# A change to a kernel

A Trainium2 kernel in raw Bass. Each change is traced through the code before it is run; then its result is given, and at the end why.

## The inputs

From the reference program:

~~~python
D_MODEL = 1024
BATCH = 1
SEQ = 512
DEPTH = 2
HEAD_DIM = 64
BLOCK = 128
ROPE_THETA = 10000.0
EPS = 1e-6
FOX_HEADS = 8
DSA_HEADS = 8
IDX_HEADS = 4
IDX_DIM = 64
DSA_TOPK_MAX = 256
RET_HEADS = 8
SWA_Q_HEADS = 8
SWA_KV_HEADS = 2
SWA_WINDOW = 128
N_BRANCH = 4
BRANCH_WIDTH = 8 * HEAD_DIM
D_FF = 2816
CONV_WIDTH = 3
COL_SIZES = (
    FOX_HEADS * HEAD_DIM, FOX_HEADS * HEAD_DIM, FOX_HEADS * HEAD_DIM, FOX_HEADS,
    DSA_HEADS * HEAD_DIM, HEAD_DIM, HEAD_DIM, IDX_HEADS * IDX_DIM, IDX_DIM, IDX_HEADS,
    RET_HEADS * HEAD_DIM, RET_HEADS * HEAD_DIM, RET_HEADS * HEAD_DIM, RET_HEADS * HEAD_DIM,
    SWA_Q_HEADS * HEAD_DIM, SWA_KV_HEADS * HEAD_DIM, SWA_KV_HEADS * HEAD_DIM,
    N_BRANCH * D_MODEL,
)
N_IN = sum(COL_SIZES)
DEPTH_2 = 1
GRID_W = 64
CTX_LEN = 256
MIX_W = D_MODEL
F_GROUPS = 4
F_DIM = D_MODEL // 8
FOURIER_W = F_GROUPS * F_DIM
GDN_HEADS = 4
GDN_DK = D_MODEL // 8
GDN_DV = D_MODEL // 8
QK_W = GDN_HEADS * GDN_DK
V_W = GDN_HEADS * GDN_DV
def setup_inputs(seed=0):
    out = dict(first_inputs(seed))
    for name, value in second_inputs(seed + 1).items():
        if name != "x":
            out[name + "_2"] = value
    return out
def setup_inputs(seed=0):
    import zlib
    import numpy as np
    out = dict(_drawn_inputs(seed))
    spreads = {}
    factors = {'ret_norm': 4.931,
     'attn_sinks': 35.136,
     'conv_b': 4.493,
     'ctx_2': 4.5,
     'c_ctx_2': 8.0,
     'g_gdn_2': 2.889,
     'forget_bias': 34.28,
     'ffn_norm': 3.412}
    for name, (base, spread) in spreads.items():
        noise = np.random.default_rng([zlib.crc32(name.encode()), seed]).standard_normal(out[name].shape)
        drawn = base * np.exp(spread * noise) if base else spread * noise
        out[name] = __import__('jax').numpy.asarray(drawn.astype(out[name].dtype))
    for name, factor in factors.items():
        out[name] = (out[name] * factor).astype(out[name].dtype)
    return out
~~~

## The kernel

This version passes the check below. Parts that the changes do not touch are left out, as marked.

~~~python
from contextlib import ExitStack
import numpy as np
import concourse.bass as bass
from concourse import mybir
F32 = mybir.dt.float32
F32R = mybir.dt.float32r
ALU = mybir.AluOpType
ACT = mybir.ActivationFunctionType
AX_X = mybir.AxisListType.X
P = 128
D_MODEL, SEQ, DEPTH = 1024, 512, 2
KC = D_MODEL // P
TB = SEQ // P
HEAD_DIM, HEADS, IDX_HEADS, N_BRANCH = 64, 8, 4, 4
PAIRS = HEADS // 2
D_FF = 2816
FC = D_FF // P
# ... lines 18 to 33 left out
GH, GD, CHUNK = 4, 128, 64
XB = (SEQ + CTX) // P
# ... lines 36 to 42 left out
MERGE_ITEM = (0, 0, 3, 3)
ADA_ITEM = (1, 2, 4)
SLOTS = 6
HI_SLOTS = 3
FFN_ITEMS = 3 * FC
HIDDEN_OPEN = 2
OPEN = 1
BANKS = 2
PV_LAG, TR_LAG = 3, 2
STEPS = 2 * TB
GATES_FIRST = {"A": 0, "B": 5, "D": 5}
# ... lines 54 to 56 left out
DECAY_ITEM = 6
# ... lines 58 to 72 left out
class Plan:
    def __init__(self):
        self.item_base, self.out_base, self.slot_base, self.bank_base, self.items = {}, {}, {}, {}, {}
        for table in (LAYER, TAIL):
            n = m = 0
            slot, bank = [0] * SLOTS, [0] * BANKS
# ... lines 79 to 91 left out
        self.slack, done = {}, {}
# ... lines 93 to 101 left out
    def item(self, name, layer, turn, j):
        return layer * self.layer_items + turn * self.items[name] + (self.item_base[name] + j)
    def slot_free(self, name, layer, turn, j, later):
        return self.result(name, layer, turn, 0) + (OPEN - self.slack[name, j, later])
    def done(self, name, layer, turn, j):
        return self.result(name, layer, turn, j) + (OPEN + 1)
    def landed(self, name, layer, turn, j):
        s = j % SLOTS
        per = len(range(s, self.items[name], SLOTS))
        return s, (layer * (16 * self.layer_slot[s]) + turn * (16 * per)
                   + 16 * (self.slot_base[name][s] + j // SLOTS + 1))
# ... lines 113 to 119 left out
PLAN = Plan()
# ... lines 121 to 124 left out
    at = 0
# ... lines 126 to 137 left out
CONST_N = sum(CONSTS.values())
def build_program(nc, x_in, stream, small_in, const_in, ctx_in, out):
    with ExitStack() as ctx:
# ... lines 141 to 144 left out
        def sem(name):
            return ctx.enter_context(nc.semaphore(name))
        xT = sb("xT", [P, KC, SEQ])
        hT = sb("hT", [P, KC, SEQ])
        wide = sb("wide", [P, 58, SEQ])
        gates = wide[:, 0:32, :]
        yT = wide[:, 32:48, :]
        ring = sb("ring", [P, SLOTS, KC * P])
        small = sb("small_sb", [P, SMALL_N])
        const = sb("const_sb", [P, CONST_N])
# ... lines 155 to 158 left out
        swapped, swapped_sin = wide[:, 56, :], wide[:, 57, :]
        def same_place(name, at, shape, dtype=F32R):
            return nc.alloc_sbuf_tensor_at(f"{name}_{at}_as_{dtype}", shape, dtype, offset=place[name] + at * SEQ * 4)
        hT_lo = same_place("hT", 0, [P, KC, SEQ])
        ring_lo = same_place("ring", 0, [P, SLOTS, KC * P])
# ... lines 164 to 166 left out
        ring_hi = same_place("wide", 52, [P, HI_SLOTS, KC * P])
# ... lines 168 to 187 left out
        cos, sin, ident, causal, before, tri, barred, upto, chunk_ones, levels = (
            const[:, CONST_AT[k]:CONST_AT[k] + CONSTS[k]] for k in CONSTS)
# ... lines 190 to 211 left out
        def over_rope(n):
# ... lines 213 to 215 left out
            return const[:, at:at + n]
        SC = 2 * XB * GH
        abt = over_rope(XB * 16)
        zz, gg, beta, half_beta, gcum, egc, ed, bs, bg, eqs = (over_rope(SC) for _ in range(10))
# ... lines 220 to 224 left out
        osum, oscale = over_rope(TB * GH), over_rope(TB * GH)
        minus_half = sb("minus_half", [P, 8 * XB])
# ... lines 227 to 229 left out
        dense = psum("dense", [P, BANKS, SEQ])
        scores = psum("scores", [P, 2, SEQ])
        turned = psum("turned", [P, 2, SEQ])
        O = psum("O", [P, SEQ])
        Yt = psum("Yt", [P, SEQ])
        side_a, side_b = (probs[:, 0, :], Y[:]), (probs[:, 1, :], gC[:])
        grid_in = (swapped, swapped_sin)
        s_x, s_small, s_const = sem("x_landed"), sem("small_landed"), sem("const_landed")
        landed = [sem(f"item_landed{s}") for s in range(SLOTS)]
        dense_done = sem("dense_done")
        evacuated = [sem(f"dense_evacuated{b}") for b in range(BANKS)]
        s_init = sem("init_done")
        squared, square_used, norm_root, norm_inv, h_ready = (
            sem("squared"), sem("square_used"), sem("norm_root"), sem("norm_inv"), sem("h_ready"))
        swap_ready, swap_mul, rope_done = sem("swap_ready"), sem("swap_mul"), sem("rope_done")
        f_dve, f_act, f_bcast, f_copied = (sem("f_dve"), sem("f_act"), sem("f_bcast"), sem("f_copied"))
        dots_ready, relu_ready, score_step, topk_step = (
            sem("dots_ready"), sem("relu_ready"), sem("score_step"), sem("topk_step"))
        scores_ready, logits_ready, negmax_ready, probs_ready, turned_ready, turned_copied, pv_done = (
            sem("scores_ready"), sem("logits_ready"), sem("negmax_ready"), sem("probs_ready"),
            sem("turned_ready"), sem("turned_copied"), sem("pv_done"))
        settled = sem("wait_taken")
        biased = sem("scores_biased")
        y_sum, y_inv, y_norm, y_turned, y_stored = (
            sem("y_sum"), sem("y_inv"), sem("y_norm"), sem("y_turned"), sem("y_stored"))
        st_ready, st_decayed, rv_done, gc_tanh = (
            sem("st_ready"), sem("st_decayed"), sem("rv_done"), sem("gc_tanh"))
        gn_step, gn_pow, yc_norm, yc_turned, yc_stored = (
            sem("gn_step"), sem("gn_pow"), sem("yc_norm"), sem("yc_turned"), sem("yc_stored"))
        merge_add, masks_ready = sem("merge_add"), sem("masks_ready")
        s_io, cond_step, mod_step, h_scaled, x_added = (
            sem("ctx_landed_out_stored"), sem("cond_step"), sem("mod_step"), sem("h_scaled"), sem("x_added"))
        ab_step, ab_act, ab_sums, l2_squared, l2_used, l2_sums, l2_var, l2_ready = (
            sem("ab_step"), sem("ab_act"), sem("ab_sums"), sem("l2_squared"), sem("l2_used"), sem("l2_sums"),
            sem("l2_var"), sem("l2_ready"))
        cq_taps, cq_tanh, cq_done, cq_conv, z_tanh, z_done = (
            sem("cq_taps"), sem("cq_tanh"), sem("cq_done"), sem("cq_conv"), sem("z_tanh"), sem("z_done"))
        v_turned, v_stored, k_turned, k_scaled, kh_turned, kh_stored = (
            sem("v_turned"), sem("v_stored"), sem("k_turned"), sem("k_scaled"), sem("kh_turned"), sem("kh_stored"))
        two = lambda name: (sem(name + "_fwd"), sem(name + "_bwd"))
        u_row, u_diff, u_decay, u_kk, u_a, u_qk, u_x, u_xt, u_attn, u_t0, u_t, u_tt, u_ttc = (
            two(n) for n in ("u_row", "u_diff", "u_decay", "u_kk", "u_a", "u_qk", "u_x", "u_xt", "u_attn", "u_t0",
                             "u_t", "u_tt", "u_ttc"))
        u_as, u_z, u_zc, u_upd, u_lvl, u_kv, u_wu, u_w, u_u = (
# ... lines 274 to 283 stand in the diff
        ATT = ("A", "B", "D")
        ROPES = 4 + 4 + 1 + 4 + 8
        ROPE_BASE = {"pre": 0, "B": 4, "Dkv": 8, "D": 9, "C": 13}
        DOTS = (TB - 1) * IDX_HEADS
        TOPK_ROUNDS = TOPK // 8
        assert 2 * TOPK_ROUNDS == PAIRS * STEPS
        TOPK_STEPS = 2 * TOPK_ROUNDS * (TB - 1) + 2 * (TB - 1) + 1
# ... lines 291 to 312 left out
        def per_head(cols):
            return cols.unsqueeze(2).broadcast_to((cols.shape[0], GH, GD))
# ... lines 315 to 323 left out
        def seen(n, i=-1):
            return 2 * (n - FIRST_L) + i + 1
# ... lines 326 to 331 stand in the diff
            return QK_SCALE if name == "D" else 1.0
        @block.sync
        def _(sp):
            for freed in (dense_done, swap_mul, rope_done, y_stored, yc_stored, yc_norm, up_gate,
                          merge_add, cq_done, z_done, weights_used, *evacuated):
                sp.sem_inc(freed, OPEN)
# ... lines 338 to 340 left out
            sp.dma_start(const[:], const_in).then_inc(s_const, 16)
            def load(name, l, c, later=False):
                for j in range(PLAN.items[name]):
                    s, _ = PLAN.landed(name, l, c, j)
                    at = sp.snap(PLAN.item(name, l, c, j))
                    free = sp.snap(PLAN.slot_free(name, l, c, j, later))
                    if name in ("C", "merge"):
                        decays = sp.snap(l * PAIRS + (c + OPEN if name == "C" else PAIRS + OPEN))
# ... lines 349 to 351 left out
                    sp.wait_ge(dense_done, free)
                    sp.dma_start(ring[:, s:s + 1, :], stream[bass.ds(at, 1)].rearrange("a p n -> p a n")
                                 ).then_inc(landed[s], 16)
# ... lines 355 to 361 left out
            for name, turns, items, _ in TAIL:
                if name == "qkv":
                    sp.wait_ge(dense_done, PLAN.done("down", DEPTH - 1, 1, 3))
# ... lines 365 to 375 left out
        def _(pe):
# ... lines 377 to 383 left out
            def part(name, l, c, j, out_j, k, token_major=False, cols=P):
                s, b = j % SLOTS, out_j % BANKS
                if k == 0:
                    open_bank(name, l, c, out_j)
                    pe.wait_ge(landed[s], PLAN.landed(name, l, c, j)[1])
# ... lines 389 to 396 left out
                if k == KC - 1:
                    last.then_inc(dense_done, 1)
            def product(name, l, c, j, token_major=False, cols=P):
                for k in range(KC):
                    part(name, l, c, j, j, k, token_major, cols)
            def gate_parts(name, l, c, first, done, n):
                for m in range(done, done + n):
                    part(name, l, c, first + m // KC, first + m // KC, m % KC)
            def norm_stats(name, l, number, n=SEQ):
                b = open_bank(name, l, 0, 0)
                for k in range(KC):
# ... lines 408 to 410 left out
                    last.then_inc(square_used if k < KC - 1 else dense_done, 1)
            def three_passes(b, w_lo, w_hi, x_lo, x_hi, first, final):
                nc.tensor.matmul(dense[:, b, :], w_hi, x_hi, start=first, stop=False)
# ... lines 414 to 420 stand in the diff
                        for k in range(KC):
# ... lines 422 to 432 stand in the diff
                            item, m = divmod(j * FC + k, KC)
                            if m == 0:
                                pe.wait_ge(weights_lo, weights_no(name, l, c, item) + 1)
# ... lines 436 to 442 stand in the diff
                        last.then_inc(dense_done, 1)
            def pre(l):
                pe.wait_ge(s_const, 16)
                pe.wait_ge(masks_ready, l + 1)
                for k in range(KC):
                    pe.wait_ge(h_ready, l * (2 * KC) + (k + 1))
                    part("pre", l, 0, 0, 0, k, token_major=True, cols=TOK_COLS)
# ... lines 450 to 452 left out
                for h in range(HEADS):
                    if h >= 2:
                        pe.wait_ge(f_copied, l * HEADS + (h - 1))
                    for j in range(TB):
# ... lines 457 to 461 left out
                pe.wait_ge(rope_done, rope_no("pre", l, 0, 3) + OPEN)
# ... lines 463 to 473 left out
            def attention(name, l, c):
# ... lines 475 to 486 left out
                done = GATES_FIRST[name]
                gate_parts(name, l, c, first_gate, 0, done)
                if name != "A":
                    pe.wait_ge(rope_done, rope_no(name, l, c) + (OPEN + 1))
# ... lines 491 to 542 left out
            def retention(l, c):
# ... lines 544 to 547 left out
                done = 0
# ... lines 549 to 579 left out
            with pe.Fori(0, DEPTH) as l:
# ... lines 581 to 596 left out
                with pe.Fori(0, KC) as d:
                    for n in range(N_BRANCH):
                        b = open_bank("merge", l, d, n)
                        s, count = PLAN.landed("merge", l, d, MERGE_ITEM[n])
# ... lines 601 to 606 left out
                        if n < ADA_T:
                            s, count = PLAN.landed("merge", l, d, ADA_ITEM[n])
# ... lines 609 to 836 left out
            for t in range(TB):
                pe.wait_ge(p_dve, P_MEANS + t + 1)
# ... lines 839 to 845 stand in the diff
            with pe.Fori(0, KC // 2) as c:
                for j in range(2):
                    b = open_bank("out2", L, c, j)
                    pe.wait_ge(landed[j], PLAN.landed("out2", L, c, j)[1])
                    for k in range(KC):
                        last = nc.tensor.matmul(dense[:, b, :], ring[:, j, k * P:(k + 1) * P], yT[:, k, :],
                                                start=(k == 0), stop=(k == KC - 1))
                    last.then_inc(dense_done, 1)
            norm_stats("norm3", L, N_3)
            norm_stats("norm4", L, N_4)
            up("up2", L)
            down("down2", L)
            norm_stats("norm5", L, N_5)
        @block.scalar
        def _(act):
            def result_in(name, l, c, j):
                act.wait_ge(dense_done, PLAN.done(name, l, c, j))
# ... lines 863 to 873 left out
            def swap(name, l, c, j, r):
                b, _ = result_in(name, l, c, j)
                act.wait_ge(swap_mul, r + OPEN)
# ... lines 877 to 880 left out
            def copy(name, l, c, j, dst, scale=1.0, cols=P, blocks=TB):
                b, _ = result_in(name, l, c, j)
# ... lines 883 to 887 left out
                nc.scalar.activation(dst, src, ACT.Copy, scale=scale).then_inc(evacuated[b], 1)
            def gate(name, l, c, j, g):
                at = act.snap(gate_index(name, c) + g)
                b, _ = result_in(name, l, c, j)
# ... lines 892 to 958 left out
            def retention(l, c):
# ... lines 960 to 963 left out
                b, _ = result_in("C", l, c, 3)
# ... lines 965 to 972 left out
            with act.Fori(0, DEPTH) as l:
# ... lines 974 to 986 left out
                with act.Fori(0, FC // 2) as c:
                    for half in range(2):
                        F = act.snap(l * FC + c * 2 + half)
                        act.wait_ge(hidden_ready, F + (HIDDEN_OPEN - 1))
                        for j in range(2):
                            b, _ = result_in("up", l, c, 2 * half + j)
# ... lines 993 to 997 left out
                        _, held = PLAN.bank("up", l, c, 2 * half)
# ... lines 999 to 1009 left out
            with act.Fori(0, 4) as c3:
                for third in range(3):
# ... lines 1012 to 1014 left out
                    for j, (lo, n) in enumerate(((0, SEQ), (SEQ, CTX))):
                        b, _ = result_in("qkv", L, c3, 2 * third + j)
# ... lines 1017 to 1023 left out
                    nc.scalar.activation(tanh, cv[:, bass.ds(c, 1), :], ACT.Tanh, scale=0.5).then_inc(cq_tanh, 1)
            with act.Fori(0, 4) as c:
                b, _ = result_in("uz", L, c, 0)
                settle(act)
                nc.scalar.activation(yT[:, bass.ds(c, 1), :], dense[:, b:b + 1, :], ACT.Copy).then_inc(evacuated[b], 1)
                act.wait_ge(z_done, c + OPEN)
                b, _ = result_in("uz", L, c, 1)
# ... lines 1031 to 1040 left out
            for cc in range(8):
                if cc >= 2:
                    act.wait_ge(l2_used, cc - 1)
                sq = (probs, probsT)[cc % 2][:].rearrange("p a n -> p (a n)")
                nc.scalar.activation(sq[:, 0:XB * P], cv[:, cc, :], ACT.Square).then_inc(l2_squared, 1)
            for r in range(2):
                b, _ = result_in("four", L, 0, r)
                nc.scalar.activation((wc, ws)[r], dense[:, b, :], ACT.Copy, scale=FFT_SCALE).then_inc(evacuated[b], 1)
# ... lines 1049 to 1058 left out
            for t in range(XB):
                act.wait_ge(v_turned, t + 1)
                nc.scalar.activation(vtok[:, t, :], bankB[t % 2], ACT.Copy).then_inc(v_stored, 1)
            for t in range(XB):
                act.wait_ge(kh_turned, t + 1)
                nc.scalar.activation(khT[:, t, :], bankC[t % 2], ACT.Copy).then_inc(kh_stored, 1)
            for n in range(UNITS):
# ... lines 1066 to 1069 left out
                if isl:
                    for d in range(2):
                        act.wait_ge(u_xt[d], n - FIRST_L + 1)
                        nc.scalar.activation(W2["attnT"][d], bankC[d], ACT.Copy).then_inc(u_attn[d], 1)
                for d in range(2):
                    act.wait_ge(u_tt[d], n + 1)
                    nc.scalar.activation(W2["TT"][d], bankB[d], ACT.Copy).then_inc(u_ttc[d], 1)
                for lev in range(1, LEVELS):
                    for d in range(2):
                        act.wait_ge(u_z[d], n * (LEVELS - 1) + lev)
                        nc.scalar.activation(W2["Z"][d], bankB[d], ACT.Copy).then_inc(u_zc[d], 1)
                for d in range(2):
                    act.wait_ge(u_wu[d], n + 1)
                    nc.scalar.activation(W2["wT"][d], bankA[d], ACT.Copy).then_inc(u_w[d], 1)
            for t in range(TB):
                d = int(t < 2)
                act.wait_ge(c_o3[d], 4)
                nc.scalar.activation(SQ4[t], o2[t], ACT.Square).then_inc(p_sq, 1)
            with act.Fori(0, KC // 2) as c:
                for j in range(2):
                    at = act.snap(c * 2 + j)
                    b, _ = result_in("out2", L, c, j)
                    settle(act)
                    nc.scalar.activation(hT[:, bass.ds(at, 1), :], dense[:, b:b + 1, :], ACT.Copy
                                         ).then_inc(evacuated[b], 1)
# ... lines 1095 to 1118 stand in the diff
            with act.Fori(0, 2) as c:
                for j in range(4):
                    at = act.snap(c * 4 + j)
                    b, _ = result_in("down2", L, c, j)
                    settle(act)
                    nc.scalar.activation(hT[:, bass.ds(at, 1), :], dense[:, b:b + 1, :], ACT.Copy, scale=0.5
# ... lines 1125 to 1127 left out
        def _(dve):
            def result_in(name, l, c, j):
                dve.wait_ge(dense_done, PLAN.done(name, l, c, j))
                return PLAN.bank(name, l, c, j)
            def norm(name, l, number, gain, dst, src=xT, n=SEQ, sem=h_ready):
# ... lines 1133 to 1135 left out
                dve.wait_ge(norm_root, number + 1)
                nc.vector.reciprocal(Y[:, 0:n], gC[:, 0:n]).then_inc(norm_inv, 1)
                dve.wait_ge(norm_inv, number + 1)
# ... lines 1139 to 1149 stand in the diff
                        dve.wait_ge(h_ready, ready + (k + 1))
                        nc.vector.tensor_copy(hT_hi[:, k, :], hT[:, k, :]).then_inc(h_hi, 1)
                    if k % 2:
# ... lines 1153 to 1160 stand in the diff
                here = bass.ds(f, 1)
                dve.wait_ge(up_gate, done + OPEN)
                nc.vector.tensor_tensor(hidden[:, here, :], probsT[:, 1:2, :], other[half].rearrange("p (a n) -> p a n", a=1),
                                        ALU.mult).then_inc(hidden_ready, 1)
                dve.wait_ge(hidden_ready, done + HIDDEN_OPEN)
                nc.vector.tensor_copy(hidden_hi[:, here, :], hidden[:, here, :]).then_inc(hidden_hi_ready, 1)
# ... lines 1167 to 1188 stand in the diff
                nc.vector.tensor_tensor(dst, dense[:, b, :], cos, ALU.mult).then_inc(evacuated[b], 1)
                dve.wait_ge(evacuated[b], held + 1)
                dve.wait_ge(swap_mul, r + (OPEN + 1))
                nc.vector.tensor_tensor(dst, dst, swapped_sin[:], ALU.add).then_inc(rope_done, 1)
            def pre(l):
                b, held = PLAN.bank("pre", l, 0, 0)
                dve.wait_ge(evacuated[b], held + 1)
                z = logf[:, 0, :].rearrange("p (t h) -> p t h", t=TB)
                at = dve.snap(l * HEADS + SMALL["forget_bias"])
                bias = small[:, bass.ds(at, HEADS)].unsqueeze(1).broadcast_to((P, TB, HEADS))
# ... lines 1199 to 1204 left out
                nc.vector.scalar_tensor_tensor(out=logf[:, 3, :], in0=logf[:, 0, :], scalar=0.0,
                                               in1=logf[:, 2, :], op0=ALU.min, op1=ALU.subtract).then_inc(f_dve, 1)
# ... lines 1207 to 1234 left out
            def topk_part(l, c, s):
                for i in range(1, TB):
                    work = sel[:, SEL + i, 0:(i + 1) * P]
                    dve.wait_ge(topk_step, l * TOPK_STEPS + c * (STEPS * (TB - 1)) + (TB + s * (TB - 1) + i - (TB - 1)))
# ... lines 1239 to 1244 left out
            def topk_mask(l):
                dve.wait_ge(topk_step, (l + 1) * TOPK_STEPS - (TB - 1))
# ... lines 1247 to 1297 left out
            def retention(l, c):
# ... lines 1299 to 1305 left out
                slot, count = PLAN.landed("C", l, c, DECAY_ITEM)
# ... lines 1307 to 1320 left out
                nc.vector.tensor_tensor(by_head(Y), by_head(O), bcast(mean), ALU.subtract).then_inc(gn_step, 1)
# ... lines 1322 to 1346 left out
            nc.vector.memset(minus_half[:], -0.5).then_inc(s_init, 1)
# ... lines 1348 to 1354 left out
            with dve.Fori(0, DEPTH) as l:
# ... lines 1356 to 1358 left out
                nc.vector.tensor_copy(masks[:], const[:, at:at + 3 * P]).then_inc(masks_ready, 1)
# ... lines 1360 to 1370 left out
                for b in range(BANKS):
                    dve.wait_ge(evacuated[b], held_before("merge", l, b))
                settle(dve)
                with dve.Fori(0, KC) as d:
                    for n in range(N_BRANCH):
                        b, held = result_in("merge", l, d, n)
                        g = dve.snap(d + KC * n)
                        tmp = hT[:, bass.ds(d, 1), :] if n == 0 else (Y if n % 2 else gC)[:].rearrange("p (a n) -> p a n", a=1)
                        nc.vector.scalar_tensor_tensor(out=tmp, in0=gates[:, bass.ds(g, 1), :], scalar=1.0,
# ... lines 1380 to 1382 left out
                        if n:
                            dve.wait_ge(merge_add, l * (3 * KC) + d * 3 + (n - 1 + OPEN))
                            nc.vector.tensor_tensor(hT[:, bass.ds(d, 1), :], hT[:, bass.ds(d, 1), :], tmp, ALU.add
                                                    ).then_inc(merge_add, 1)
                bias = small[:, bass.ds(l * ADA_L + SMALL["b_ada"], ADA_L)].unsqueeze(2).broadcast_to((P, ADA_L, 2))
                nc.vector.tensor_tensor(mod[:, bass.ds(l * (2 * ADA_L), 2 * ADA_L)].rearrange("p (s w) -> p s w", w=2),
                                        Yt[:, 0:2 * ADA_L].rearrange("p (s w) -> p s w", w=2), bias, ALU.add
                                        ).then_inc(mod_step, 1)
                with dve.Fori(0, KC // 2) as c:
                    for j in range(2):
                        b, held = result_in("out", l, c, j)
# ... lines 1394 to 1401 stand in the diff
                with dve.Fori(0, FC // 2) as c:
                    for half in range(2):
# ... lines 1404 to 1410 stand in the diff
                                u = (side_a, side_b)[j][half][:, shift:SEQ]
                                nc.vector.scalar_tensor_tensor(out=u, in0=dense[:, b, 0:SEQ - shift],
                                                               scalar=small[:, bass.ds(at + tap, 1)], in1=u,
                                                               op0=ALU.mult, op1=ALU.add).then_inc(done, 1)
# ... lines 1415 to 1423 left out
                def add_down(c, j):
                    b, held = result_in("down", l, c, j)
# ... lines 1426 to 1432 stand in the diff
            m4 = mod[:].rearrange("p (s k w) -> p s k w", s=6, w=2)
            dve.wait_ge(mod_step, DEPTH)
# ... lines 1435 to 1451 left out
            norm("normX", L, N_X, lambda k: gain[:, 1, k:k + 1], hctx, src=xc, n=CTX, sem=h_scaled)
            shifted(N_X, hctx, 0, 1, CTX, 0)
            norm("normL", L, N_L, lambda k: gain[:, 0, k:k + 1], hx, sem=h_scaled)
# ... lines 1455 to 1484 left out
            dve.wait_ge(evacuated[0], PLAN.bank("ab", L, 0, 0)[1] + 1)
# ... lines 1486 to 1502 left out
            dve.wait_ge(l2_sums, 1)
# ... lines 1504 to 1527 left out
            for n in range(UNITS):
# ... lines 1529 to 1559 left out
                for d, b in both:
                    dve.wait_ge(u_t0[d], n + 1)
                    nc.vector.tensor_tensor(heads(W2["T"][d]), ident.unsqueeze(1).broadcast_to((P, GH, P)),
                                            heads(W2["A_level"][d]), ALU.subtract).then_inc(u_t[d], 1)
                for lev in range(1, LEVELS):
                    for d, b in both:
# ... lines 1566 to 1568 left out
                        nc.vector.tensor_tensor(W2["TT"][d], W2["TT"][d], bankC[d], ALU.subtract).then_inc(u_lvl[d], 1)
# ... lines 1570 to 1595 left out
                                                    ).then_inc(c_o2[d], 1)
            for t in range(TB):
                dve.wait_ge(p_sq, t + 1)
# ... lines 1599 to 1615 stand in the diff
            norm("norm4", L, N_4, lambda k: gain[:, 3, k:k + 1], hT, sem=h_scaled)
            shifted(N_4, hT, 3, 0, SEQ, 2 * KC)
# ... lines 1618 to 1621 left out
            with dve.Fori(0, FC // 2) as c:
                for half in range(2):
                    f = dve.snap(c * 2 + half)
                    b, held = result_in("up2", L, c, 2 * half + 1)
                    at = dve.snap(f * 9 + SMALL["dwc"])
                    dve.wait_ge(taps, f + (2 * DEPTH * FC + 1))
                    dve.wait_ge(evacuated[b], held + 1)
                    for m, (dy, dx) in enumerate(others):
                        r0, r1, c0, c1 = max(0, -dy), rows8 - max(0, dy), max(0, -dx), GRID_W - max(0, dx)
                        u = grid(side_b[half])[:, r0:r1, c0:c1]
                        v = grid(grid_in[half])[:, r0 + dy:r1 + dy, c0 + dx:c1 + dx]
                        if m:
                            dve.wait_ge(conv_step, f * 8 + (2 * DEPTH * FC + m))
                        nc.vector.scalar_tensor_tensor(out=u, in0=v,
                                                       scalar=small[:, bass.ds(at + (3 * (dy + 1) + dx + 1), 1)],
                                                       in1=u, op0=ALU.mult, op1=ALU.add
                                                       ).then_inc(conv_step, 1)
                    dve.wait_ge(up_tanh, f + (DEPTH * FC + 1))
                    nc.vector.scalar_tensor_tensor(out=probsT[:, 1, :], in0=probsT[:, 0, :], scalar=1.0,
# ... lines 1641 to 1648 stand in the diff
        def _(pool):
            def swap_sin(r):
# ... lines 1651 to 1678 stand in the diff
                with pool.Fori(0, ROPES - 2 * PAIRS) as r:
                    swap_sin(l * ROPES + r)
                with pool.Fori(0, PAIRS) as c:
                    R = pool.snap(l * PAIRS + c)
# ... lines 1683 to 1685 left out
                    nc.gpsimd.tensor_tensor(inv_std[:], var[:], halves[:], ALU.pow).then_inc(gn_pow, 1)
                ffn("up", l)
            pool.wait_ge(l2_var, 1)
            nc.gpsimd.tensor_tensor(l2s[:], l2v[:], minus_half[:], ALU.pow).then_inc(l2_ready, 1)
            pool.wait_ge(kh_stored, XB)
            for n in range(UNITS):
# ... lines 1692 to 1710 left out
                if n >= 4:
# ... lines 1712 to 1715 left out
                            pool.wait_ge(c_o2[1 - d], seen(7 - n, 1))
                            nc.gpsimd.tensor_tensor(o2[b][hs, :], o2[b][hs, :], W2["oscan"][d][hs, :], ALU.add
                                                    ).then_inc(c_o3[d], 1)
# ... lines 1719 to 1725 stand in the diff
def _columns():
    sizes = dict(qA=512, kA=512, vA=512, fA=8, qB=512, kB=64, vB=64, qI=256, kI=64, wI=4, qC=512, kC=512,
                 vC=512, gC=512, qD=512, kD=128, vD=128, gates=4096)
    return dict(zip(sizes, np.cumsum([0] + list(sizes.values()))[:-1].tolist()))
AT = _columns()
def _layer_items(a, l):
# ... lines 1732 to 1759 left out
    down = np.concatenate([_blocks(a["w_down"][l][:, d * P:(d + 1) * P]) for d in range(KC)], 1)
# ... lines 1761 to 1769 left out
def _tail_items(a):
# ... lines 1771 to 1781 left out
    at = np.arange(SEQ)
# ... lines 1783 to 1789 left out
    down = np.concatenate([_blocks(w_down[:, d * P:(d + 1) * P]) for d in range(KC)], 1)
# ... lines 1791 to 1802 left out
    half = HEAD_DIM // 2
# ... lines 1804 to 1852 left out
~~~

## The check

Each version is built for the chip and then run in the instruction-level simulator with its race detector on. The run must end, and the outputs must be finite and agree with the reference within bounds. A version can fail by a data race, a semaphore race, a deadlock, NaN or inf, wrong values, a read of memory that it has not written, or a refusal by the build. The simulator fills memory that was never written with NaN and refuses most reads of bytes that still belong to an earlier tile.

## Change 1, to the kernel above

~~~diff
--- before.py
+++ after.py
@@ -274,10 +274,11 @@
             two(n) for n in ("u_as", "u_z", "u_zc", "u_upd", "u_lvl", "u_kv", "u_wu", "u_w", "u_u"))
         c_ws, c_v, c_sd, c_s, c_oi, c_o1, c_o2, c_o3 = (
             two(n) for n in ("c_ws", "c_v", "c_sd", "c_s", "c_oi", "c_o1", "c_o2", "c_o3"))
-        p_sq, p_dve, p_pow, p_turned = (sem(n) for n in ("p_sq", "p_dve", "p_pow", "p_turned"))
+        p_sq, p_dve = (sem(n) for n in ("p_sq", "p_dve"))
         P_SUMS, P_MEANS, P_SCALED, P_GATED = TB, TB + 1, 2 * TB + 1, 3 * TB + 1
-        weights_hi, weights_lo, weights_used, hidden_hi_ready, hidden_lo_ready, h_hi, h_lo_even, h_lo_odd = (
-            sem(n) for n in ("weights_hi", "weights_lo", "weights_used", "hidden_hi_ready", "hidden_lo_ready",
+        hi_landed = [sem(f"hi_landed{s}") for s in range(HI_SLOTS)]
+        weights_lo, weights_used, hidden_hi_ready, hidden_lo_ready, h_hi, h_lo_even, h_lo_odd = (
+            sem(n) for n in ("weights_lo", "weights_used", "hidden_hi_ready", "hidden_lo_ready",
                              "h_hi", "h_lo_even", "h_lo_odd"))
         taps, conv_step, up_tanh, up_gate, hidden_ready = (
             sem("taps"), sem("conv_step"), sem("up_tanh"), sem("up_gate"), sem("hidden_ready"))
@@ -326,6 +327,8 @@
         block = ctx.enter_context(nc.Block())
         def weights_no(name, l, c, j):
             return l * FFN_ITEMS + (c * 4 + j if name.startswith("up") else c * (FC // 2) + (j + 2 * FC))
+        def hi_slot(name, c, j):
+            return weights_no(name, 0, c, j) % HI_SLOTS
         def settle(eng):
             eng.sem_inc(settled, 1)
         def softmax_scores(name):
@@ -414,7 +417,7 @@
                 nc.tensor.matmul(dense[:, b, :], w_hi, x_lo, start=False, stop=False)
                 return nc.tensor.matmul(dense[:, b, :], w_lo, x_hi, start=False, stop=final)
             def up(name, l):
-                with pe.Fori(0, FC // 2) as c:
+                for c in range(FC // 2):
                     for j in range(4):
                         b = open_bank(name, l, c, j)
                         pe.wait_ge(weights_lo, weights_no(name, l, c, j) + 1)
@@ -422,11 +425,11 @@
                             cols = slice(k * P, (k + 1) * P)
                             if j == 0:
                                 pe.wait_ge(h_lo_odd if k % 2 else h_lo_even, l * (KC // 2) + (k // 2 + 1))
-                            last = three_passes(b, ring_lo[:, j, cols], ring_hi[:, j % 2, cols], hT_lo[:, k, :],
+                            last = three_passes(b, ring_lo[:, j, cols], ring_hi[:, hi_slot(name, c, j), cols], hT_lo[:, k, :],
                                                 hT_hi[:, k, :], k == 0, k == KC - 1)
                         last.then_inc(dense_done, 1)
             def down(name, l):
-                with pe.Fori(0, 2) as c:
+                for c in range(2):
                     for j in range(4):
                         b = open_bank(name, l, c, j)
                         for k in range(FC):
@@ -436,7 +439,7 @@
                             if j == 0 and k in (0, FC - 2, FC - 1):
                                 pe.wait_ge(hidden_lo_ready, l * FC + max(k + 1, FC - 2))
                             cols = slice(m * P, (m + 1) * P)
-                            last = three_passes(b, ring_lo[:, item % SLOTS, cols], ring_hi[:, item % HI_SLOTS, cols],
+                            last = three_passes(b, ring_lo[:, item % SLOTS, cols], ring_hi[:, hi_slot(name, c, item), cols],
                                                 hidden_lo[:, k, :], hidden_hi[:, k, :], k == 0, k == FC - 1)
                             if m == KC - 1 and item < FC // 2 - 1:
                                 last.then_inc(weights_used, 1)
@@ -839,7 +842,7 @@
                 for h in range(GH):
                     last = nc.tensor.transpose((bankA + bankB)[t][:, h * P:(h + 1) * P], o2[t][:, h * P:(h + 1) * P],
                                                ident)
-                last.then_inc(p_turned, 1)
+                last.then_inc(l2_sums, 1)
             pe.wait_ge(p_dve, P_GATED)
             evac_wait("four", L, 0, 13)
             settle(pe)
@@ -1095,24 +1098,18 @@
             norm("norm3", L, N_3, hT)
             act.wait_ge(x_added, KC)
             norm("norm4", L, N_4)
-            def up_split(c, j):
-                slot, count = PLAN.landed("up2", L, c + j // 2, (j + 2) % 4)
-                act.wait_ge(landed[slot], count)
-                nc.scalar.activation(ring_hi[:, j % 2, :], ring[:, slot, :], ACT.Copy).then_inc(weights_hi, 1)
             with act.Fori(0, FC // 2) as c:
                 for half in range(2):
                     f = act.snap(c * 2 + half)
                     act.wait_ge(hidden_ready, f + (DEPTH * FC + HIDDEN_OPEN - 1))
                     b, _ = result_in("up2", L, c, 2 * half)
                     nc.scalar.activation(side_a[half], dense[:, b, :], ACT.Copy).then_inc(evacuated[b], 1)
-                    up_split(c, 2 * half)
                     at = act.snap(f * 9 + SMALL["dwc"])
                     b, held = result_in("up2", L, c, 2 * half + 1)
                     settle(act)
                     nc.scalar.activation(side_b[half], dense[:, b, :], ACT.Identity,
                                          scale=small[:, bass.ds(at + 4, 1)]).then_inc(taps, 1)
                     nc.scalar.activation(grid_in[half], dense[:, b, :], ACT.Copy).then_inc(evacuated[b], 1)
-                    up_split(c, 2 * half + 1)
                     act.wait_ge(conv_step, f * 8 + (2 * DEPTH * FC + 8))
                     act.wait_ge(up_gate, f + (DEPTH * FC + OPEN))
                     nc.scalar.activation(probsT[:, 0, :], side_b[half], ACT.Tanh, scale=0.5).then_inc(up_tanh, 1)
@@ -1139,11 +1136,6 @@
                 for k in range(KC):
                     nc.vector.scalar_tensor_tensor(out=dst[:, k, 0:n], in0=src[:, k, 0:n], scalar=gain(k),
                                                    in1=Y[:, 0:n], op0=ALU.mult, op1=ALU.mult).then_inc(sem, 1)
-            def split_weights(name, l, c, j):
-                slot, count = PLAN.landed(name, l, c, j)
-                hi = j % (2 if name.startswith("up") else HI_SLOTS)
-                dve.wait_ge(landed[slot], count)
-                nc.vector.tensor_copy(ring_hi[:, hi, :], ring[:, slot, :]).then_inc(weights_hi, 1)
             def split_h(l, ready):
                 for k in range(KC + 1):
                     if k < KC:
@@ -1153,8 +1145,6 @@
                         dve.wait_ge(h_hi, l * KC + k)
                         nc.vector.tensor_tensor(hT_lo[:, k - 1, :], hT[:, k - 1, :], hT_hi[:, k - 1, :],
                                                 ALU.subtract).then_inc(h_lo_even, 1)
-            def up_split(name, l, c, j):
-                split_weights(name, l, c + j // 2, (j + 2) % 4)
             def store_hidden(l, c, half, other):
                 f = dve.snap(c * 2 + half)
                 done = dve.snap(l * FC + c * 2 + (half + 1))
@@ -1167,22 +1157,6 @@
                 dve.wait_ge(hidden_hi_ready, done)
                 nc.vector.tensor_tensor(hidden_lo[:, here, :], hidden[:, here, :], hidden_hi[:, here, :], ALU.subtract
                                         ).then_inc(hidden_lo_ready, 1)
-            def down_steps(name, l, evacuate):
-                used = l * (2 * (FC // 2 - 1)) + OPEN
-                for c in range(2):
-                    steps = [(KC * (j - 3) + KC - 1, 0, c, j) for j in range(2, FC // 2)]
-                    if c == 0:
-                        steps += [(KC * (j + 8) + KC - 1, 0, 1, j) for j in range(2)]
-                    steps += [(FC * (j + 1) - 1, 1, c, j) for j in range(4)]
-                    for _, is_result, cc, j in sorted(steps):
-                        if is_result:
-                            evacuate(cc, j)
-                            continue
-                        if cc == 1 and j == 1:
-                            dve.wait_ge(dense_done, PLAN.done(name, l, 0, 3))
-                        elif cc or j > 2:
-                            dve.wait_ge(weights_used, used + (cc * (FC // 2 - 1) + j - (2 if j > 2 else j // 2)))
-                        split_weights(name, l, cc, j)
             def rope(name, l, c, j, r, dst):
                 b, held = result_in(name, l, c, j)
                 dve.wait_ge(swap_ready, r + 1)
@@ -1394,8 +1368,6 @@
                         x = xT[:, bass.ds(c * 2 + j, 1), :]
                         nc.vector.scalar_tensor_tensor(out=x, in0=dense[:, b:b + 1, :], scalar=0.5, in1=x,
                                                        op0=ALU.mult, op1=ALU.add).then_inc(evacuated[b], 1)
-                for j in range(2):
-                    split_weights("up", l, 0, j)
                 norm("norm2", l, 2 * l + 1, lambda k: small[:, bass.ds(l * KC + (SMALL["ffn_norm"] + k), 1)], hT)
                 split_h(l, l * (2 * KC) + KC)
                 settle(dve)
@@ -1404,7 +1376,6 @@
                         F = dve.snap(l * FC + c * 2 + half)
                         for j in range(2):
                             b, held = result_in("up", l, c, 2 * half + j)
-                            up_split("up", l, c, 2 * half + j)
                             at = dve.snap((l * (2 * FC) + c * 2 + (half + j * FC)) * 4 + SMALL["conv"])
                             dve.wait_ge(taps, F * 2 + (j + 1))
                             for shift, tap, done in ((1, 1, conv_step), (2, 0, evacuated[b])):
@@ -1426,7 +1397,9 @@
                     x = xT[:, c * 4 + j, :]
                     nc.vector.scalar_tensor_tensor(out=x, in0=dense[:, b, :], scalar=0.5, in1=x,
                                                    op0=ALU.mult, op1=ALU.add).then_inc(evacuated[b], 1)
-                down_steps("down", l, add_down)
+                for c in range(2):
+                    for j in range(4):
+                        add_down(c, j)
             norm("normf", DEPTH, N_F, lambda k: small[:, SMALL["final_norm"] + k:SMALL["final_norm"] + k + 1], xT)
             L = DEPTH
             sm = lambda name, at=0, n=1: small[:, SMALL[name] + at:SMALL[name] + at + n]
@@ -1599,17 +1572,15 @@
                 nc.vector.tensor_reduce(osum[:, t * GH:(t + 1) * GH], heads(SQ4[t]), AX_X, ALU.add).then_inc(p_dve, 1)
             dve.wait_ge(p_dve, P_SUMS)
             nc.vector.tensor_scalar(osum[:], osum[:], 1.0 / GD, EPS, ALU.mult, ALU.add).then_inc(p_dve, 1)
-            dve.wait_ge(p_pow, 1)
+            dve.wait_ge(l2_ready, 2)
             for t in range(TB):
                 nc.vector.tensor_tensor(heads(o2[t]), heads(o2[t]), per_head(oscale[:, t * GH:(t + 1) * GH]), ALU.mult
                                         ).then_inc(p_dve, 1)
             for t in range(TB):
-                dve.wait_ge(p_turned, t + 1)
+                dve.wait_ge(l2_sums, t + 2)
                 z = zT[:, :, t * P:(t + 1) * P]
                 nc.vector.scalar_tensor_tensor(out=z, in0=heads((bankA + bankB)[t]), scalar=half_gdn[:, 0:1], in1=z,
                                                op0=ALU.mult, op1=ALU.mult).then_inc(p_dve, 1)
-            for j in range(2):
-                split_weights("up2", L, 0, j)
             norm("norm3", L, N_3, lambda k: gain[:, 2, k:k + 1], hT, src=hT)
             residual(N_3)
             dve.wait_ge(x_added, KC)
@@ -1641,8 +1612,6 @@
                                                    in1=side_b[half], op0=ALU.add, op1=ALU.mult).then_inc(up_gate, 1)
                     dve.wait_ge(evacuated[0], PLAN.bank("up2", L, c, 2 * half)[1] + 1)
                     store_hidden(L, c, half, side_a)
-            dve.wait_ge(weights_hi, weights_no("down2", L, 0, 2))
-            down_steps("down2", L, lambda c, j: None)
             norm("norm5", L, N_5, lambda k: gain[:, 4, k:k + 1], hT, src=hT)
             residual(N_5)
         @block.gpsimd
@@ -1651,28 +1620,48 @@
                 pool.wait_ge(swap_ready, r + 1)
                 pool.wait_ge(rope_done, r + OPEN)
                 nc.gpsimd.tensor_tensor(swapped_sin[:], swapped[:], sin, ALU.mult).then_inc(swap_mul, 1)
-            def low_weights(name, l, c, j):
-                hi = j % (2 if name.startswith("up") else HI_SLOTS)
-                slot = j % SLOTS
-                pool.wait_ge(weights_hi, weights_no(name, l, c, j) + 1)
-                nc.gpsimd.tensor_tensor(ring_lo[:, slot, :], ring[:, slot, :], ring_hi[:, hi, :], ALU.subtract
+            def item_at(w):
+                return ("", w // 4, w % 4) if w < 2 * FC else ("down", *divmod(w - 2 * FC, FC // 2))
+            def consumed(name, l, w):
+                kind, c, j = item_at(w)
+                down = name.replace("up", "down")
+                if kind == "":
+                    pool.wait_ge(dense_done, PLAN.done(name, l, c, j))
+                elif j == FC // 2 - 1:
+                    pool.wait_ge(dense_done, PLAN.done(down, l, c, 3))
+                else:
+                    pool.wait_ge(weights_used, l * (2 * (FC // 2 - 1)) + (OPEN + c * (FC // 2 - 1) + j + 1))
+            def high_weights(name, l, w):
+                kind, c, j = item_at(w)
+                at = pool.snap(PLAN.item(kind and name.replace("up", "down") or name, l, c, j))
+                if w >= HI_SLOTS:
+                    consumed(name, l, w - HI_SLOTS)
+                nc.gpsimd.dma_start(ring_hi[:, w % HI_SLOTS:w % HI_SLOTS + 1, :],
+                                    stream[bass.ds(at, 1)].rearrange("a p n -> p a n")
+                                    ).then_inc(hi_landed[w % HI_SLOTS], 16)
+            def low_weights(name, l, w):
+                kind, c, j = item_at(w)
+                slot, count = PLAN.landed(kind and name.replace("up", "down") or name, l, c, j)
+                pool.wait_ge(landed[slot], count)
+                pool.wait_ge(hi_landed[w % HI_SLOTS], l * (16 * FFN_ITEMS // HI_SLOTS) + 16 * (w // HI_SLOTS + 1))
+                nc.gpsimd.tensor_tensor(ring_lo[:, slot, :], ring[:, slot, :], ring_hi[:, w % HI_SLOTS, :], ALU.subtract
                                         ).then_inc(weights_lo, 1)
             def ffn(name, l):
-                for j in range(2):
-                    low_weights(name, l, 0, j)
+                pool.wait_ge(dense_done, PLAN.done("merge", l, KC - 1, N_BRANCH - 1) if name == "up"
+                             else PLAN.done("out2", l, 0, 0))
+                for w in range(HI_SLOTS):
+                    high_weights(name, l, w)
+                for w in range(2):
+                    low_weights(name, l, w)
                 for k in range(1, KC, 2):
                     pool.wait_ge(h_hi, l * KC + (k + 1))
                     nc.gpsimd.tensor_tensor(hT_lo[:, k, :], hT[:, k, :], hT_hi[:, k, :], ALU.subtract
                                             ).then_inc(h_lo_odd, 1)
                 settle(pool)
-                with pool.Fori(0, FC // 2) as c:
-                    for half in range(2):
-                        for j in range(2 * half, 2 * half + 2):
-                            low_weights(name, l, c + j // 2, (j + 2) % 4)
-                down = name.replace("up", "down")
-                for c in range(2):
-                    for j in range(0 if c else 2, FC // 2):
-                        low_weights(down, l, c, j)
+                for w in range(2, FFN_ITEMS):
+                    if w + 1 < FFN_ITEMS:
+                        high_weights(name, l, w + 1) if w + 1 >= HI_SLOTS else None
+                    low_weights(name, l, w)
             pool.wait_ge(s_const, 16)
             pool.wait_ge(s_init, INITS)
             with pool.Fori(0, DEPTH) as l:
@@ -1719,7 +1708,7 @@
                     for d in range(2):
                         pool.wait_ge(c_o3[d], 2 * (n - 4) + 2)
             pool.wait_ge(p_dve, P_MEANS)
-            nc.gpsimd.tensor_tensor(oscale[:], osum[:], minus_half[:, 0:TB * GH], ALU.pow).then_inc(p_pow, 1)
+            nc.gpsimd.tensor_tensor(oscale[:], osum[:], minus_half[:, 0:TB * GH], ALU.pow).then_inc(l2_ready, 1)
             ffn("up2", DEPTH)
 def _blocks(w, cols=P):
     return w.reshape(-1, P, P).transpose(1, 0, 2).reshape(P, -1)
~~~

### Trace

1. Hunks in order.
- Semaphores: `p_pow`, `p_turned` and `weights_hi` go; `hi_landed[0..2]` arrive. The total stays equal (-3, +3).
- `hi_slot` is new: `weights_no(name, 0, c, j) % HI_SLOTS`.
- PE `up` and `down`: `Fori` becomes Python `range`; the `ring_hi` index becomes `hi_slot`.
- PE transposes of `o2` increment `l2_sums` instead of `p_turned`.
- ACT: `up_split` and its two calls go from the up2 loop.
- DVE: `split_weights`, `up_split`, `down_steps` and their calls go; `add_down` runs in a plain double loop; waits move to `l2_ready, 2` and `l2_sums, t + 2`.
- Pool: `high_weights` loads `ring_hi` from `stream` by DMA; `low_weights` subtracts; `ffn` runs over w = 0..65; the `oscale` pow increments `l2_ready`.

2. Slot numbering. FC = 22, so FFN_ITEMS = 66. For up, w = 4c+j, 0..43; for down, w = 44+11c+j, 44..65. `item_at(43)` = ("", 10, 3), `item_at(44)` = ("down", 0, 0), `item_at(65)` = ("down", 1, 10). PE `hi_slot` gives the same w modulo 3: up (0,2) is 2, up (5,1) is w=21, slot 0, and down (1,10) is 65, slot 2. Writer and reader agree.

3. `hi_landed` counts. Each slot gets 22 items a layer, and `16 * FFN_ITEMS // HI_SLOTS` = 352 = 16*22. For l=0, w=0 the wait is 16; for w=65 it is 16*(21+1) = 352; for l=1, w=0 it is 368. Can two DMAs on one slot be in flight together? `high_weights(w)` first waits `consumed(w-3)`, and PE reached that item only after `weights_lo`, which follows the landed wait. One DMA per slot semaphore at a time, so no partial increments mix.
At a layer's start the first three loads skip `consumed`, but `ffn` waits for the new layer's last merge result, or for out2. That lies behind the whole earlier down on PE, whose MATMULs complete in program order according to the Trainium skill's TensorE page.

4. Can Pool and PE lock? At w, Pool issues load w+1, which waits for item w-2, then makes low w. PE needs low w-2 for item w-2, and that was made two trips earlier. For w=2, load 3 waits for up (0,0), whose low came before the loop, as did the odd `hT_lo` blocks. Mid-trip w=46: load 47 waits `consumed(44)`, `weights_used` at l*20+OPEN+1, the increment of down item 0. Last trips: w=64 issues load 65, waiting for down (1,7), count l*20+OPEN+10+8; w=65 issues nothing. Item 10 of each c has no `weights_used` increment, and `consumed` uses the fourth down result there. No cycle shows.

5. Is the new DMA legal? `ring_hi` comes from `same_place` with default dtype F32R. By the Trainium skill's DMA page a float32r destination counts as a cast, and casts must issue from GpSimd; `nc.gpsimd.dma_start` does so. The destination is SBUF, [P, 1, 1024], matching the rearranged item. The declaration of `stream` is outside the printed lines, so its exact dtype is not judged. The rounding is then made by the DMA instead of a copy, and `ring - ring_hi` still takes the remainder of whatever landed.

6. The reused semaphores. DVE waits `l2_sums, 1` early and then t+2, so 2..5; PE adds four. DVE's second `l2_ready` wait is 2: `l2s` gave 1 and `oscale` gives the second. Each is raised by one engine in the printed lines. The new thresholds fit one earlier increment apiece, the value the old code waits for.

7. Removed waits. DVE loses its `landed` and `weights_used` waits together with the copies that needed them. Pool now waits `landed[slot]` before reading `ring` and overwriting it through `ring_lo`, which aliases the same bytes. In `add_down`, `result_in` supplies the result wait. `dve.wait_ge(weights_hi, weights_no("down2", L, 0, 2))` also goes; it had stood between the up2 loop and DVE's own down splits, the first of them into slot 2. What else lives in slot 2?

8. Bytes of `ring_hi`. `same_place("wide", 52, [P, HI_SLOTS, KC * P])` starts at row 52 of `wide`, and each slot is 1024 fp32 values, two rows of 512. Slot 0 is rows 52-53, slot 1 rows 54-55, slot 2 rows 56-57. The line `swapped, swapped_sin = wide[:, 56, :], wide[:, 57, :]` puts those two buffers exactly on slot 2.
Before, up used `j % 2`, hence only rows 52-55; slot 2 was touched by down alone. Now up items w = 2, 5, 8, ..., 41 use slot 2.

9. Layers 0 and 1: does anything use rows 56-57 during up? Rope uses them, but PE waits for rope results ahead of the attention and retention products that precede merge, and `ffn("up", l)` waits for the last merge result. The printed up loop uses `side_a` and `side_b`, which are `probs`, `Y` and `gC`. No conflict is visible there. The next layer's `swap` follows a later dense result, behind down's last read of slot 2.

10. up2: `grid_in = (swapped, swapped_sin)` is unchanged, so rows 56 and 57 are live inside this loop. ACT runs `nc.scalar.activation(grid_in[half], dense[:, b, :], ACT.Copy)`, and DVE reads them in the eight taps as `v = grid(grid_in[half])`.
First trip, f=0: Pool loads w=2 into rows 56-57 before the loop, and `low_weights` for w=2 reads them. PE item (0,2) reads them as `ring_hi[:, 2, cols]`. Meanwhile ACT writes row 56 after up2 result (0,1).

11. Is ACT's write ordered after the reads of w=2? Its waits are `hidden_ready`, result (0,0), then result (0,1). The latter shows that PE finished item 1, and nothing about item 2 or Pool's low for w=2. In the other direction, PE's bank wait for item 2 concerns the bank of item 0, freed by the `side_a[0]` copy, which ACT issues before the grid write. Only item 3 would wait for the bank that the grid copy frees. So PE's 24 matmuls of item 2 and ACT's write to row 56 have no order: ACT can replace half of the weights while PE streams them.

12. Next trip, for the opposite hazard: w=5 = (1,1) also uses slot 2. Its DMA waits only `consumed(2)`, the result of up2 (0,2). DVE may still be reading row 56 for f=0's taps, and for f=1 ACT writes row 57 after result (0,3). Neither `conv_step` nor `up_gate` is waited for by Pool. That DMA can overwrite convolution input, and ACT's f=1 write can overwrite the newly loaded weights. The same holds through w=41. Could an unprinted alias change save it? The definitions of `ring_hi`, `swapped` and `grid_in` are all printed and unchanged, so the suspicion stands.

13. Weighing. Indexing, counts, semaphore reuse and progress hold. The fault is the shared storage of `ring_hi` slot 2 with `grid_in` during up2: the ACT write, PE and Pool reads, Pool's DMA write and DVE reads are not ordered. Wrong values may follow too, but the unordered accesses exist on every schedule and the race detector should meet them at the first up2 trip. The forecast is a data race on rows 56-57 of `wide`.

Verdict before the run: it fails with a data race (chance of passing: 4 in 100).

### Result

The version failed with a data race.

~~~text
RaceCondition: Single-core race (core 0)
WRITE(wide) without proper synchronization with prior op READ(wide_52_as_dt.float32r_55) which is Pool instruction #469, but this WRITE is only synchronized with Pool instructions through #467.
Prior Instruction I-14428 :  PL TensorTensor wait:S[hi_landed2]>=720 out=[dt.float32r@ring_0_as_dt.float32r_50_set+2048:[[6144, 128], [1, 1024]]] in=[dt.float32@ring_set+2048:[[6144, 128], [1, 1024]], dt.float32r@wide_52_as_dt.float32r_55_set+2048:[[3072, 128], [1, 1024]]] op=AluOpType.subtract  update:S[weights_lo]++1
Current Instruction I-10261 : ACT Activation out=[dt.float32@wide_set+28672:[[29696, 128], [1, 512]]] in=[dt.float32@dense_set+512:[[1024, 128], [1, 512]], 0, 1, 0] func=ActivationFunctionType.Copy  update:S[dense_evacuated1]++1
~~~

## Trying a fix

Steps 8 to 11 found this fault. The Pool read is `low_weights` for up2 item 2: 720 = 2*352 + 16. The ACT write starts at 28672 = 56*512, which is `grid_in[0]`. The grids need storage outside `ring_hi`; the `scores` PSUM banks suit ACT and DVE.

~~~diff
--- before.py
+++ after.py
@@ -234,5 +234,5 @@
         Yt = psum("Yt", [P, SEQ])
         side_a, side_b = (probs[:, 0, :], Y[:]), (probs[:, 1, :], gC[:])
-        grid_in = (swapped, swapped_sin)
+        grid_in = (scores[:, 0, :], scores[:, 1, :])
         s_x, s_small, s_const = sem("x_landed"), sem("small_landed"), sem("const_landed")
         landed = [sem(f"item_landed{s}") for s in range(SLOTS)]
~~~

Rows 56 and 57 then hold only weights during up2, which also closes step 12. ACT writes each fp32 grid into its own PSUM bank, and DVE reads it as its only PSUM input; `conv_step` still orders reuse. Earlier users of `scores` likely finish before PE passes `P_GATED`. The risks are an unprinted use of `scores` in the tail, the unprinted `grid` helper, or a later fault in down2 that the first one hid. Chance of passing: 82 in 100.

The patched version passed the check.

The pass confirms the cure in the simulator: the `grid_in` accesses no longer share bytes with `ring_hi` slot 2. The patched version was not run on a chip. No wait is added and the whole change stays; the price is that the two `scores` banks are taken during up2. The try marks as likely its guess about earlier users of `scores` in left-out lines. `turned`, of the same shape, is another candidate, if left-out lines leave it free.

## Why change 1 failed

Two names for the same rows need an order between every write under one and every access under the other, and in up2 several such pairs between `ring_hi` slot 2 and `grid_in` had none.

The passing kernel used `j % 2` for up, rows 52 to 55; slot 2 served the down phases alone, and in down2 behind DVE's `weights_hi` wait.

A chip can be harmed too: PE's item 2 streams `ring_hi` slot 2 with no order against ACT's write, and the Trainium skill's architecture page calls unsynced access to the same memory a real hazard.

The trace in hindsight. The forecast before the run was right. Steps 8, 10 and 11 decided it. The message names the Pool read and the ACT write; the PE read in step 11 is unordered too but not reported.

Step 12 stops short with "The same holds through w=41": 44 % 3 = 2, so w=44, down (0,0), also loads slot 2, waiting only for w=41, up2 (10,1), while the last taps and the f=21 grid copy may be pending. The patched version has none of these hazards, since `grid_in` left those rows.

Step 9 rested partly on left-out lines for retention's rope waits. The patched version settles, for the simulator, the doubts over the cast, counts and deadlock in steps 3 to 6.

To carry over. When a change lets a scratch ring use more of its slots in an earlier phase, map every slot to rows of the underlying buffer and check each other name for those rows, in every phase that reuses the ring.
